# A change to a kernel

A Trainium2 kernel in Tile. Each change is traced through the code before it is run; then its result is given, and at the end why.

## The inputs

From the reference program:

~~~python
D_MODEL = 1024
BATCH = 1
SEQ = 2048
DEPTH = 2
DEC_BATCH = 8
DEC_SEQ = 16
PAST_LEN = 512
CHUNK = 64
N_MIXERS = 2
N_GDN = (DEPTH + 1) // 2
N_DIFF = DEPTH // 2
RMS_EPS = 1e-6
F32 = jnp.float32
GDN_HEADS = 8
GDN_DK = 128
GDN_DV = 128
GDN_QK_WIDTH = GDN_HEADS * GDN_DK
GDN_WIDTH = GDN_HEADS * GDN_DV
CONV_WIDTH = 4
GDN_CONV_CH = 2 * GDN_QK_WIDTH + GDN_WIDTH
GDN_IN = GDN_CONV_CH + GDN_WIDTH + 2 * GDN_HEADS
DIFF_HEADS = 8
DIFF_QK_DIM = 64
DIFF_V_DIM = 2 * DIFF_QK_DIM
DIFF_QK_WIDTH = DIFF_HEADS * 2 * DIFF_QK_DIM
DIFF_WIDTH = DIFF_HEADS * DIFF_V_DIM
DIFF_IN = 2 * DIFF_QK_WIDTH + 2 * DIFF_WIDTH
Q_BLOCK = 128
ROPE_THETA = 10000.0
kernel_name = "hybrid_gdn_diffattn_stream_step"
_drawn_inputs = setup_inputs
def setup_inputs(seed: int = 0) -> dict:
    key = jax.random.key(seed)
    ks = iter(jax.random.split(key, 32))
    def nrm(shape, s=1.0):
        return jax.random.normal(next(ks), shape, F32) * s
    def unif(shape, lo, hi):
        return jax.random.uniform(next(ks), shape, F32, lo, hi)
    dt = jnp.exp(unif((N_GDN, GDN_HEADS), math.log(1e-3), math.log(1e-1)))
    return {
        "x_prompt": nrm((BATCH, SEQ, D_MODEL)),
        "x_sample": nrm((DEC_BATCH, DEC_SEQ, D_MODEL)),
        "c_prompt": nrm((BATCH, D_MODEL)),
        "c_sample": nrm((DEC_BATCH, D_MODEL)),
        "state_gdn": nrm((N_GDN, DEC_BATCH, GDN_HEADS, GDN_DK, GDN_DV), 0.1),
        "cache_conv": nrm((N_GDN, DEC_BATCH, CONV_WIDTH - 1, GDN_CONV_CH)),
        "cache_k": nrm((N_DIFF, DEC_BATCH, PAST_LEN, DIFF_HEADS, 2 * DIFF_QK_DIM)),
        "cache_v": nrm((N_DIFF, DEC_BATCH, PAST_LEN, DIFF_HEADS, DIFF_V_DIM)),
        "norm_pre": 1.0 + nrm((DEPTH, D_MODEL), 0.02),
        "norm_post": 1.0 + nrm((DEPTH, D_MODEL), 0.02),
        "w_ada": nrm((DEPTH, D_MODEL, 3 * D_MODEL), 0.5 * D_MODEL ** -0.5),
        "b_ada": nrm((DEPTH, 3 * D_MODEL), 0.02),
        "w_in_gdn": nrm((N_GDN, D_MODEL, GDN_IN), D_MODEL ** -0.5),
        "conv_gdn": nrm((N_GDN, CONV_WIDTH, GDN_CONV_CH), CONV_WIDTH ** -0.5),
        "a_log_gdn": jnp.log(unif((N_GDN, GDN_HEADS), 1.0, 16.0)),
        "dt_bias_gdn": dt + jnp.log(-jnp.expm1(-dt)),
        "onorm_gdn": 1.0 + nrm((N_GDN, GDN_DV), 0.02),
        "w_out_gdn": nrm((N_GDN, GDN_WIDTH, D_MODEL), GDN_WIDTH ** -0.5),
        "w_in_diff": nrm((N_DIFF, D_MODEL, DIFF_IN), D_MODEL ** -0.5),
        "lam_q1": nrm((N_DIFF, DIFF_QK_DIM), 0.1),
        "lam_k1": nrm((N_DIFF, DIFF_QK_DIM), 0.1),
        "lam_q2": nrm((N_DIFF, DIFF_QK_DIM), 0.1),
        "lam_k2": nrm((N_DIFF, DIFF_QK_DIM), 0.1),
        "subln_diff": 1.0 + nrm((N_DIFF, DIFF_V_DIM), 0.02),
        "w_out_diff": nrm((N_DIFF, DIFF_WIDTH, D_MODEL), DIFF_WIDTH ** -0.5),
    }
def setup_inputs(seed=0):
    import zlib
    import numpy as np
    out = dict(_drawn_inputs(seed))
    spreads = {}
    factors = {'norm_post': 6.86,
     'onorm_gdn': 8.0,
     'lam_q1': 8.0,
     'lam_k1': 8.0,
     'lam_q2': 6.655,
     'lam_k2': 8.0,
     'subln_diff': 8.0}
    for name, (base, spread) in spreads.items():
        noise = np.random.default_rng([zlib.crc32(name.encode()), seed]).standard_normal(out[name].shape)
        drawn = base * np.exp(spread * noise) if base else spread * noise
        out[name] = jnp.asarray(drawn.astype(out[name].dtype))
    for name, factor in factors.items():
        out[name] = (out[name] * factor).astype(out[name].dtype)
    return out
~~~

## The kernel

This version passes the check below. Parts that the changes do not touch are left out, as marked.

~~~python
import math
from contextlib import ExitStack
import numpy as np
import concourse.bacc as bacc
import concourse.bass as bass
import concourse.tile as tile
from concourse import mybir
from concourse._compat import with_exitstack
from concourse.bass_utils import run_bass_kernel_spmd
F32 = mybir.dt.float32
F32R = mybir.dt.float32r
U32 = mybir.dt.uint32
# ... lines 13 to 15 left out
PSUM = bass.MemoryType.PSUM
DRAM = bass.MemoryType.DRAM
P = 128
# ... lines 19 to 30 left out
def _layout():
    off = 0
    for name, n in (("ident", 128), ("bmask", 8), ("eo", 2), ("sum4", 16), ("utri", 128), ("utri16", 128), ("blk16", 128),
                    ("lev", 64 * len(LEVELS)), ("half", 128), ("neg", 128), ("neg16", 128),
# ... lines 35 to 39 left out
def _constants():
# ... lines 41 to 56 left out
    for i, m in enumerate(LEVELS):
# ... lines 58 to 63 left out
    put("half", hm)
# ... lines 65 to 69 left out
def _rope_tables(seq):
    half = 32
    inv = np.float32(1.0) / (10000.0 ** (np.arange(half) / half)).astype(np.float32)
# ... lines 73 to 77 left out
class Weave:
# ... lines 79 to 93 left out
    def __init__(self, tc, kept):
# ... lines 95 to 103 left out
        self.places = {}
# ... lines 105 to 194 left out
    def spawn(self, gen, prio=0.0):
        t = dict(gen=gen, at=0.0, by=None, eng="pe", wait=None, take=None, prio=-prio, n=self.n)
        if self.cur:
            t["at"], t["by"] = self.cur["at"], self.cur["by"]
        self.n += 1
        self.streams.append(t)
    def phase(self):
        self.ev = {k: t for k, t in self.ev.items() if k[0] == "w"}
        self.places = {k: p for k, p in self.places.items() if k == (id(self.kept), "wz") or k[:2] in ("wq", "hT")}
    def done(self, key):
        self.ev[key] = self.cur["at"], self.cur["by"]
# ... lines 206 to 208 left out
    def tile(self, pool, shape, dtype, tag, bufs, eng="pe"):
        places = self.places.setdefault((id(pool), tag), [(0.0, None)] * bufs)
        k = yield Weave._Take(places, eng, range(bufs))
        t = pool.tile(shape, dtype, name=f"{tag}{k}", bufs=1)
        self.held[id(t)] = ([(places, k)], t)
        return t
    def hold(self, tiles, tag, eng="pe", among=None, span=1):
        places = self.places.setdefault(tag, [(0.0, None)] * len(tiles))
        k = yield Weave._Take(places, eng, among or range(len(tiles)))
        for i in range(1, span):
            yield Weave._Take(places, eng, (k + i,))
        self.held[id(tiles[k])] = ([(places, k + i) for i in range(span)], tiles[k])
        return tiles[k]
    def keep(self, tag, make, eng="pe"):
        places = self.places.setdefault(tag, [(0.0, None)])
        yield Weave._Take(places, eng, (0,))
        t = make()
        self.held[id(t)] = ([(places, 0)], t)
        return t
    def free(self, *tiles):
        for t in tiles:
            t = getattr(t, "t", t)
            for places, k in self.held.pop(id(t))[0]:
                assert places[k] is None
                places[k] = self.cur["at"], self.cur["by"]
    class _Take:
        def __init__(self, places, eng, among):
            self.places, self.eng, self.among = places, eng, among
        def free(self):
            return [k for k in self.among if self.places[k] is not None]
    def run(self):
        while self.streams:
            best, bk = None, None
            for t in self.streams:
# ... lines 243 to 247 left out
                if t["take"] is not None:
# ... lines 249 to 251 left out
                    r = max(r, min(self.when(t["take"].places[k], t["eng"]) for k in free))
# ... lines 253 to 262 left out
            if t["take"] is not None:
                p = t["take"].places
# ... lines 265 to 286 left out
def body(ctx, tc, I, O):
# ... lines 288 to 298 left out
    HALVES = [groups_of(first), groups_of(second)]
    where = {t: (gi, i) for half in HALVES for gi, ts in enumerate(half) for i, t in enumerate(ts)}
# ... lines 301 to 308 left out
    psB = ctx.enter_context(tc.tile_pool(name="psB", bufs=2, space=PSUM))
    turn = dict(A=0, B=0, st=0)
    W = Weave(tc, wpool)
    v, s, g, sy, pe = W.v, W.s, W.g, W.sy, W.pe
# ... lines 313 to 334 left out
    W.parts[wq.tensor.name] = 2 * KT * P
# ... lines 336 to 351 left out
    def bankB():
        turn["B"] ^= 1
        return psB.tile([P, 512], F32, name=f"bB{turn['B']}", bufs=1)
# ... lines 355 to 427 left out
    def vectors_in(ap):
# ... lines 429 to 437 left out
        for i, nm in enumerate(("lam_q1", "lam_k1", "lam_q2", "lam_k2")):
# ... lines 439 to 457 left out
    def load(key, w, ranges, kind):
# ... lines 459 to 465 left out
        def part(k, st, src):
# ... lines 467 to 477 left out
            if left[0] == 0:
                W.done(key)
# ... lines 480 to 490 left out
    def ada_load(key, l, f, hh, pool=None):
# ... lines 492 to 494 left out
        for k4 in range(0, KT, 4):
# ... lines 496 to 501 left out
            W.done(key + (k4,))
# ... lines 503 to 514 left out
    def ada_end(l, f, hh, bank, pa):
# ... lines 516 to 534 left out
        W.done(("w", "A", l, f, hh))
# ... lines 536 to 545 left out
    def hT_of(half, gi, eng="s"):
        n = len(HALVES[half][gi]) * P
        own = gi == len(HALVES[half]) - 1
        pool = tails[half] if own else hpool
        return (yield from W.keep(f"hT{gi}" + (f"_{half}" if own else ""), lambda: pool.tile(
# ... lines 551 to 565 left out
    def h_parts(l, half, gi, xs, pool):
        left = dict(x=KT, h=KT)
        hT = hTs[l, half, gi] = yield from hT_of(half, gi)
        for kt in range(KT):
            W.spawn(h_part(l, half, gi, kt, xs, hT, pool, left), 2)
    def h_part(l, half, gi, kt, xs, hT, pool, left):
        tiles = HALVES[half][gi]
# ... lines 573 to 576 left out
        ps = yield from W.tile(psB, [P, 512], F32, "bB", 2)
# ... lines 578 to 588 left out
        getattr(W, e).tensor_tensor(out=hT[:, 1, kt, 0:n], in0=ht[:, 0:n], in1=hT[:, 0, kt, 0:n].bitcast(F32),
                                    op=ALU.subtract)
        W.free(ht)
        left["h"] -= 1
        if left["h"] == 0:
            W.done(("w", "h", l, half, gi))
# ... lines 595 to 609 left out
            v.tensor_tensor(out=h3, in0=p3, in1=adaA[:, l, kt, 1:9, None].broadcast_to([P, NB, DS]), op=ALU.mult)
            v.tensor_tensor(out=h3, in0=h3, in1=adaB[:, l, kt, 1:9, None].broadcast_to([P, NB, DS]), op=ALU.add)
    def tok(hT, i):
        return lambda kt: (hT[:, 0, kt, i * P:(i + 1) * P], hT[:, 1, kt, i * P:(i + 1) * P])
    def out_loads(l, hi_):
        w = I[("w_out_gdn", "w_out_diff")[l]][0]
        return [(("w", "out", l, hi_, i), w, [(i * 256, 256)], k)
                for i, k in enumerate((("wide", 0, 2), (0, 2, "wide"))[l])]
    def start(half, pool, nx):
        xs = {}
        def rows(gi, t, left):
            yield from scale_rows(xs[t], pool)
            left.remove(t)
            if not left:
                yield from h_parts(0, half, gi, xs, pool)
        for gi, tiles in enumerate(HALVES[half]):
            left = set(tiles)
            for t in tiles:
                x = xs[t] = yield from W.tile(pool, [P, D], F32, "xn", nx, "sy")
                sy.dma_start(x, x_rows[t])
                W.spawn(rows(gi, t, left), 3)
    def first_start(pool):
        W.phase()
        todo = [("w", "ada", 0, f, hh) for hh in range(2) for f in (1, 0)]
        def ada():
            for i, x in enumerate(todo):
                yield from ada_load(x, *x[2:], pool)
                if i == 0:
                    W.spawn(start(0, pool, 8), 3)
        def apply():
            for x in todo:
                yield from ada_apply(x, *x[2:], lambda: W.tile(psA, [P, 512], F32, "bA", 2))
        W.spawn(ada(), 2)
        W.spawn(apply(), 3)
        def loads():
            yield (todo[-1] + (4,),)
            yield from load_all(gdn_loads(0)[:4])
        W.spawn(loads(), 0)
        W.run()
        W.ordered = False
    def turn_over(l, half, t, c0, n, o, z, bank, left):
        gi, i = where[t]
        gT = gTs[l, half, gi]
        dst = (slice(c0 // P, (c0 + n) // P), slice(i * P, (i + 1) * P))
        sy.dma_start(o[:, 0:n], og[l][t][:, c0:c0 + n])
        if z is not None:
            sy.dma_start(z[:, 0:n], zg[l][t][:, c0:c0 + n])
            e = W.either(n)
            yield e
            getattr(W, e).tensor_tensor(out=o[:, 0:n], in0=o[:, 0:n], in1=z[:, 0:n], op=ALU.mult)
            W.free(z)
        ps = yield from bank()
        for k in range(n // P):
            pe.transpose(ps[:, k * P:(k + 1) * P], o[:, k * P:(k + 1) * P], ident)
        W.free(o)
        p3 = ps[:, 0:n].rearrange("p (k c) -> p k c", c=P)
        yield "s"
        s.copy(gT[:, 0, dst[0], dst[1]], p3)
        yield "v"
        v.tensor_tensor(out=gT[:, 1, dst[0], dst[1]], in0=p3, in1=gT[:, 0, dst[0], dst[1]].bitcast(F32),
                        op=ALU.subtract)
        W.free(ps)
# ... lines 672 to 682 stand in the diff
                    z = None
                    if zg[l][t] is not None:
                        z = yield from places[1]()
                    W.spawn(turn_over(l, half, t, c0, min(step, D - c0), o, z, bank, left), 2)
    def out_proj(l, hi_, groups, pool, psO, ahead):
        W.phase()
# ... lines 689 to 694 stand in the diff
        banks = [bankA(), bankA()] + [psO.tile([P, 512], F32, name=f"bO{i}", bufs=1) for i in range(4)]
        cr = pool.tile([P, D], F32, name="crow", bufs=1)
        cs = pool.tile([P, D], F32, name="crows", bufs=1) if S_T in alltiles else None
        def new(shape, tag, bufs, eng):
            return W.tile(pool, shape, F32, tag, bufs, eng)
        def loads():
            yield from load_all(out_loads(l, hi_))
            yield from load(wkey(3), I[("w_out_gdn", "w_out_diff")[l]][0], [(768, 256)],
                            Wide(pool.tile([P, 2, KT, 256], F32R, name="wx", bufs=1)))
            yield from load_all(ahead)
        def projections():
            for t in alltiles:
                gi, i = where[t]
                yield ("w", "gT", l, t),
                gT = gTs[l, hi_, gi]
                halves = []
                for hh in range(2):
                    ps = yield from W.hold(banks, "A")
                    halves.append(ps)
                    for i2 in range(2):
                        key = wkey(2 * hh + i2)
                        yield (key,)
                        yield from mm3s(ps[:, i2 * 256:i2 * 256 + 256], tok(gT, i), slots[key].cols(0, 256))
                        if t == alltiles[-1] and 2 * hh + i2 < 3:
                            W.free(slots[key])
                        yield 0
                if t == groups[gi][-1]:
                    W.free(gT)
                W.spawn(residual(t, halves), 1)
                yield 0
        def residual(t, halves):
            gi = where[t][0]
            x = xs[t] = yield from new([P, D], "x", 3 if more else 5, "sy")
            sy.dma_start(x, x_rows[t] if l == 0 else x1d[t])
            ss = tiny.tile([P, 2], F32, name="ss2", bufs=4)
            for hh in range(2):
                yield "s"
                jk = pool.tile([P, 512], F32, name="jk", bufs=1)
                s.activation(out=jk, in_=halves[hh], func=AF.Square, accum_out=ss[:, hh:hh + 1])
            yield "v"
            sst = tiny.tile([P, 1], F32, name="sst")
            v.tensor_tensor(out=sst, in0=ss[:, 0:1], in1=ss[:, 1:2], op=ALU.add)
            yield "g"
            r = tiny.tile([P, 1], F32, name="rs")
            g.tensor_scalar(r, sst, 1.0 / D, EPS, op0=ALU.mult, op1=ALU.add)
            g.tensor_tensor(out=r, in0=r, in1=cpow[:, 0:1], op=ALU.pow)
# ... lines 741 to 747 stand in the diff
                yield e
                getattr(W, e).tensor_tensor(out=x[:, c], in0=x[:, c], in1=ro, op=ALU.add)
                W.free(ro)
            sy.dma_start(x1d[t] if l == 0 else y_rows[t], x)
            if l > 0:
                W.free(x)
                return
            yield from scale_rows(x, pool)
            left[gi] -= 1
            if left[gi] == 0:
                yield from h_parts(1, hi_, gi, xs, pool)
        def gates_in():
            yield "sy"
            sy.dma_start(cr, crow[l, 0:1].broadcast_to([P, D]))
            if cs is not None:
                for b in range(NB):
                    yield "sy"
# ... lines 765 to 770 stand in the diff
        W.run()
    def gdn_loads(hi_):
        return [(("w", "gdn", hi_, typ, h), w_gdn, [(typ * 1024 + h * P, P)], "narrow")
                for h in range(H) for typ in (1, 0, 2)]
    def mm3s(out, a, b, step=1):
        for kt in range(KT):
            ah, al = a(kt)
            bh, bl = b(kt)
            pe.matmul(out, ah, bh, start=kt == 0, stop=False)
            pe.matmul(out, ah, bl, start=False, stop=False)
            pe.matmul(out, al, bh, start=False, stop=kt == KT - 1)
            if kt % step == step - 1 and kt < KT - 1:
                yield 0
    def gdn_heads(hi_, tiles_of, pool, psC, psD, ahead):
        last = hi_ == len(HALVES) - 1
        NX, NWF, NE, NV, NK, NN = ((2, 2, 5, 1, 4, 4), (3, 2, 5, 1, 5, 5))[hi_]
        W.phase()
        NGr = len(tiles_of)
        first_tt = [sum(len(t) for t in tiles_of[:i]) for i in range(NGr)]
        banks = [bankB(), bankB()] + [p.tile([P, 512], F32, name=f"b{i}", bufs=1) for p in (psC, psD) for i in range(2)]
        def bank(eng="pe"):
            return W.hold(banks, "banks", eng)
        def new(shape, tag, bufs, eng):
            return W.tile(pool, shape, F32, tag, bufs, eng)
        if hi_ == 0:
            v.memset(tailsP, 0.0)
        U, gates = {}, {}
        h_in = [hTs[0, hi_, gi] for gi in range(NGr)]
        uses = [2] * NGr
        rows_left = {t: H + 4 for ts in tiles_of for t in ts}
        def used_h(gi):
            uses[gi] -= 1
            if uses[gi] == 0:
                W.free(h_in[gi])
# ... lines 805 to 811 stand in the diff
        for Y in Ys:
            g.memset(Y, 0.0)
        if hi_ == 0:
            for _, a in areas:
                for i in range(3):
                    sy.dma_start(a[2 * i:2 * i + 2, 0:4096].rearrange("t (p c) -> t p c", c=64),
                                      Ys[0].rearrange("p t c -> p (t c)")[:, 0:64])
        extras = [("w", "z", hi_, blk) for blk in range(4)]
        if hi_ == 0:
            extras[1:1] = [("w", "ada", 0, 2, hh) for hh in range(2)] + \
                [("w", "ada", 1, f, hh) for f in range(3) for hh in range(2)]
        def loads():
            yield from load_all(gdn_loads(hi_) + ahead[1:])
        def other_loads():
            for x in extras:
                if x[1] == "ada":
                    yield from ada_load(x, *x[2:])
                else:
                    yield from load(x, w_gdn, [(3072 + x[3] * WN, WN)], "wide")
            yield from load_all(ahead[:1])
        def others():
            for x in extras:
                if x[1] == "ada":
                    yield from ada_apply(x, *x[2:], bank)
                    continue
                yield (x,)
                for gi, tiles in enumerate(tiles_of):
                    for i, t in enumerate(tiles):
                        ps = yield from bank()
                        yield from mm3s(ps[:, 0:WN], tok(h_in[gi], i), slots[x].cols(0, WN))
                        W.spawn(gate_out(t, x[3], ps))
                        yield 0
                    if x == extras[-1]:
                        used_h(gi)
                W.free(slots[x])
        def projections():
            for h in range(H):
                for gi, tiles in enumerate(tiles_of):
                    n = len(tiles) * P
                    yield ("w", "h", 0, hi_, gi),
                    d = U[h, gi] = dict(left=len(tiles))
                    for typ in (1, 0, 2):
                        key = "w", "gdn", hi_, typ, h
                        yield (key,)
                        ps = yield from W.tile(psA, [P, 512], F32, "bA", 2)
                        yield from mm3s(ps[:, 0:n], slots[key].cols(0, P),
                                        lambda kt: (h_in[gi][:, 0, kt, 0:n], h_in[gi][:, 1, kt, 0:n]))
                        if gi == NGr - 1:
                            W.free(slots[key])
                        W.spawn(conv(h, gi, typ, ps, d), 1)
                        W.spawn((queries, keys, values)[typ](h, gi, d), 2)
                        yield 0
                    if h == H - 1:
                        used_h(gi)
        def cached():
            for c8 in range(0, 24, KT):
                t = yield from new([P, NB, P], "S0", 1, "sy")
                rows = t.rearrange("p b e -> p (b e)")[0:24]
                sy.dma_start(rows, I["cache_conv"][0].rearrange("b j c -> (b j) c")[:, c8 * P:(c8 + KT) * P])
                yield "pe"
                ps = yield from bank()
                for i in range(KT):
                    pe.transpose(ps[:, i * 24:(i + 1) * 24], rows[:, i * P:(i + 1) * P], ident[0:24, 0:24])
# ... lines 875 to 878 left out
            W.done(("cc",))
        def gate_columns():
            ab = pool.tile([P, MAXT, 2 * H], F32, name="ab", bufs=1)
            for gi, tiles in enumerate(tiles_of):
# ... lines 883 to 905 left out
        def gate_values(ab):
            alltiles = [t for ts in tiles_of for t in ts]
# ... lines 908 to 971 left out
            if sp < nt:
# ... lines 973 to 982 left out
                for i, src in enumerate((eG, neG)):
# ... lines 984 to 986 left out
            W.done(("gates",))
# ... lines 988 to 994 left out
        def conv(h, gi, typ, ps, d):
            tiles = tiles_of[gi]
# ... lines 997 to 1002 left out
            d[nm] = yield from new([P, 384], nm, NV if typ == 2 else NK, "s")
# ... lines 1004 to 1017 left out
            W.done(("tail", h, gi, typ))
# ... lines 1019 to 1039 left out
            W.done(("conv", h, gi, typ))
# ... lines 1041 to 1050 left out
        def keys(h, gi, d):
            tiles = tiles_of[gi]
# ... lines 1053 to 1062 left out
            W.done(("sq", h, gi))
            kd = d["kd"] = yield from new([P, 384], "kd", NK, "s")
# ... lines 1065 to 1081 left out
            W.done(("hn", h, gi))
# ... lines 1083 to 1086 left out
            W.done(("kd", h, gi))
        def decay(h, gi, d):
            tiles = tiles_of[gi]
# ... lines 1090 to 1099 left out
            W.done(("E", h, gi))
        def values(h, gi, d):
            nt = len(tiles_of[gi])
# ... lines 1103 to 1112 left out
            W.done(("nv", h, gi))
        def queries(h, gi, d):
            nt = len(tiles_of[gi])
# ... lines 1116 to 1127 left out
            W.done(("qk", h, gi))
# ... lines 1129 to 1136 left out
        def blocks(area, nl):
# ... lines 1138 to 1159 left out
            for m in (4, 8):
                def corner(a, s_, r, c):
                    return at(a, s_ * 2 * m * 17 + r * m * 16 + c * m, (16, m), (1, m))
                def product(A, B, out):
                    for i in range(8 // m):
                        v.tensor_tensor(out=at(T, i * m ** 3, (m * m, m), (m, m), (1, m)),
                                        in0=A[i][:, :, None, :].broadcast_to([nl, m, m, m]),
                                        in1=B[i].rearrange("p k c -> p c k")[:, None].broadcast_to([nl, m, m, m]),
# ... lines 1168 to 1178 left out
        def inverse(h, gi, d):
            nt = len(tiles_of[gi])
# ... lines 1181 to 1186 left out
            W.done(("xq", h, gi))
# ... lines 1188 to 1190 left out
            for e, r in enumerate((h0, h1)):
# ... lines 1192 to 1194 left out
            for e, r in enumerate((h0, h1)):
# ... lines 1196 to 1223 left out
            g.tensor_tensor(out=Wf[:, 0:nt].rearrange("p t (a c) -> p t a c", c=64),
                            in0=Wt[:, 0:nt, None, :].broadcast_to([P, nt, 2, 64]),
                            in1=C("half").rearrange("p (a c) -> p a c", c=64)[:, None].broadcast_to([P, nt, 2, 64]),
# ... lines 1227 to 1243 left out
            W.done(("inv", h, gi))
# ... lines 1245 to 1249 left out
        def scans():
            for h in range(H):
# ... lines 1252 to 1255 left out
                for gi, tiles in enumerate(tiles_of):
# ... lines 1257 to 1260 left out
                    for i, t in enumerate(tiles):
# ... lines 1262 to 1315 left out
        def normalize(h, gi, i, d, o):
# ... lines 1317 to 1326 left out
            sy.dma_start(og[0][tiles_of[gi][i]][:, h * P:(h + 1) * P], o)
            W.free(o)
            row_done(tiles_of[gi][i])
            d["norm"] -= 1
            if d["norm"] == 0:
                W.free(d["sm"])
        def scan_sample(h, gi, i, d):
            kd, nv = d["kd"], d["nv"]
            Q, Wf = d["E"][:, i], d["Wf"][:, i]
            c = slice(i * P, (i + 1) * P)
            kt_, qt_ = d["k"][:, c], d["q"][:, c]
            eo = gates["eo"]
            S0 = yield from new([P, NB, P], "S0", 1, "sy")
            sy.dma_start(S0, I["state_gdn"][0, :, h].rearrange("b k e -> k b e"))
            pc = yield from bank()
            for p_ in range(4):
                r = slice(32 * p_, 32 * p_ + 32)
                rhs = S0[:, 2 * p_:2 * p_ + 2, :].rearrange("p b e -> p (b e)")
                pe.matmul(pc[r, 0:256], kt_[:, r], rhs, start=True, stop=True)
            y = yield from new([P, P], "ys", 1, "v")
            for i2 in range(2):
                yield "v"
                v.scalar_tensor_tensor(out=y, in0=pc[:, i2 * P:(i2 + 1) * P], scalar=eo[:, 1, i2, h:h + 1],
                                       in1=nv[:, c] if i2 == 0 else y, op0=ALU.mult, op1=ALU.add)
            yield "pe"
            pe.matmul(pc[:, 256:384], Wf, y, start=True, stop=True)
            yield "v"
            r_ = y
            v.tensor_copy(r_, pc[:, 256:384])
            W.free(pc)
            po = yield from bank()
            for p_ in range(4):
                r = slice(32 * p_, 32 * p_ + 32)
                rhs = S0[:, 2 * p_:2 * p_ + 2, :].rearrange("p b e -> p (b e)")
                pe.matmul(po[r, 0:256], qt_[:, r], rhs, start=True, stop=True)
            pe.matmul(po[:, 256:384], Q, r_, start=True, stop=True)
            o = yield from new([P, P], "o", 3, "s")
            s.activation(out=o, in_=po[:, 256:384], func=AF.Copy, scale=-1.0)
            for i2 in range(2):
                yield "v"
                v.scalar_tensor_tensor(out=o, in0=po[:, i2 * P:(i2 + 1) * P], scalar=eo[:, 0, i2, h:h + 1],
                                       in1=o, op0=ALU.mult, op1=ALU.add)
            W.free(po)
            for pp in range(4):
                yield "g"
                rb = pool.tile([P, 2, P], F32, name="rb", bufs=1)
                g.tensor_tensor(out=rb, in0=r_[:, None, :].broadcast_to([P, 2, P]),
                                in1=C("bmask")[:, 2 * pp:2 * pp + 2, None].broadcast_to([P, 2, P]), op=ALU.mult)
                pd = yield from bank()
                pe.matmul(pd[:, 0:256], kd[:, c], rb.rearrange("p b e -> p (b e)"), start=True, stop=True)
                for b2 in range(2):
                    yield "v"
                    b = 2 * pp + b2
                    v.scalar_tensor_tensor(out=S0[:, b, :], in0=S0[:, b, :], scalar=gates["eGlS"][:, b, h:h + 1],
                                           in1=pd[:, b2 * P:(b2 + 1) * P], op0=ALU.mult, op1=ALU.add)
                W.free(pd)
            used(h, gi, i)
            W.free(y)
            sy.dma_start(O["state_gdn_sample"][0, :, h].rearrange("b k e -> k b e"), S0)
            W.free(S0)
            yield from normalize(h, gi, i, d, o)
        W.spawn(gate_columns(), 8)
        if hi_ == 0:
            W.spawn(cached(), 4)
        W.spawn(loads(), 6)
        W.spawn(other_loads(), 5.5)
# ... lines 1393 to 1399 stand in the diff
        if hi_ == 0:
            outs.append((24, cc, O["conv_sample"][0].rearrange("b j c -> (b j) c")))
        if hi_ == len(HALVES) - 1:
            outs.append((3, tailsP, O["conv_prompt"][0, 0]))
        for n, src, dst in outs:
            for c4 in range(6):
                ps = yield from bank()
                for i in range(4):
                    pe.transpose(ps[0:n, i * P:(i + 1) * P], src[:, c4 * 4 + i, :], ident)
                st = yield from W.tile(stg, [P, 2 * WN], F32, "st", 2, "v")
                v.tensor_copy(st[0:n, 0:512], ps[0:n, :])
                W.free(ps)
                sy.dma_start(dst[:, c4 * 512:(c4 + 1) * 512], st[0:n, 0:512])
                W.free(st)
                yield 0
    def diff_loads(hi_):
        kinds = ("wide", 0, 2)
        return [(("w", "diff", hi_, i, h), w_diff, [(c + h * P, P) for c in ((1024, 0), (2048, 3072))[i]],
                 kinds[(2 * h + i) % 3]) for h in range(H) for i in range(2)]
    def diff_heads(hi_, tiles_of, pool, psC, psD, ahead):
        alltiles = [t for ts in tiles_of for t in ts]
        prompt = [t for t in alltiles if t != S_T]
        pairs_of = [prompt[a:a + 2] for a in range(0, len(prompt), 2)]
        if S_T in alltiles:
            pairs_of.insert(1, [S_T])
        t0 = alltiles[0]
        last = hi_ == len(HALVES) - 1
        NKB, NPB, NSB = (5, 11, 0) if last else (3, 6, 6)
        W.phase()
        rows_left = {t: 3 * H if t == S_T else H for t in alltiles}
# ... lines 1430 to 1436 stand in the diff
        def new(shape, tag, bufs, eng, dtype=F32):
            return W.tile(pool, shape, dtype, tag, bufs, eng)
        if hi_ == 0:
            constants(pool, "comb", "comb")
        tb = pool.tile([P, MAXT, 64], F32, name="ropet", bufs=1)
        runs = [0] + [i for i in range(1, len(alltiles)) if alltiles[i] != alltiles[i - 1] + 1] + [len(alltiles)]
        for a, b in zip(runs, runs[1:]):
            rows = I["rope"][alltiles[a] * P:(alltiles[a] + b - a) * P, :]
            sy.dma_start(tb[:, a:b, :], rows.rearrange("(t p) c -> p t c", p=P))
        kp, vp, U = {}, {}, {}
        def loads():
            yield from load_all(diff_loads(hi_) + ahead)
        def past(h):
            for j in range(t0 // 4):
                kp[h, j] = yield from new([P, 2, 512], "kst", NKB, "g", F32R)
                g.dma_start(kp[h, j], kst_d[h][:, :, j * 512:(j + 1) * 512])
                vp[h, j] = yield from new([P, 4, P], "vpc", NKB, "sy")
                sy.dma_start(vp[h, j], v_d[h][4 * j:4 * j + 4].rearrange("j p e -> p j e"))
            W.done(("past", h))
        def projections():
            for h in range(H):
                if t0:
                    W.spawn(past(h), 4)
                for pair in pairs_of:
                    for kind, what in enumerate((rotate, drain)):
                        key = "w", "diff", hi_, kind, h
                        yield (key,)
                        ps = yield from W.tile(psA, [P, 512], F32, "bA", 2)
                        for k, t in enumerate(pair):
                            gi, i = where[t]
                            if h == 0:
                                yield ("w", "h", 1, hi_, gi),
                            yield from mm3s(ps[:, 256 * k:256 * k + 256], tok(hTs[1, hi_, gi], i),
                                            slots[key].cols(0, 256))
                            if t == alltiles[-1]:
                                W.free(slots[key])
                            if h == H - 1 and kind == 1 and t == tiles_of[gi][-1]:
                                W.free(hTs[1, hi_, gi])
                            if k == len(pair) - 1:
                                W.spawn(what(h, pair, ps), 1)
                            yield 0
        def rotate(h, pair, ps):
            t, n = pair[0], len(pair)
            i0 = alltiles.index(t)
            def heads(a):
                return a.rearrange("p t (a c) -> p t a c", c=32)[:, 0:n]
            r1 = yield from new([P, 2, 256], "r1", 2, "v")
            r2 = yield from new([P, 2, 256], "r2", 1, "v")
            p4, r14, r24 = heads(ps.rearrange("p (t c) -> p t c", c=256)), heads(r1), heads(r2)
            v.tensor_tensor(out=r14, in0=p4, in1=tb[:, i0:i0 + n, None, 0:32].broadcast_to([P, n, 8, 32]),
                            op=ALU.mult)
            for hf in range(2):
                v.tensor_tensor(out=r24[:, :, hf::2], in0=p4[:, :, 1 - hf::2],
                                in1=tb[:, i0:i0 + n, None, 32:64].broadcast_to([P, n, 4, 32]), op=ALU.mult)
            W.free(ps)
            yield "g"
            for hf in range(2):
                g.tensor_tensor(out=r14[:, :, hf::2], in0=r14[:, :, hf::2], in1=r24[:, :, hf::2],
                                op=ALU.add if hf else ALU.subtract)
            W.free(r2)
            if t == S_T:
                sy.dma_start(k_rows[t][:, h, :], r1[:, 0, 0:P])
# ... lines 1499 to 1503 left out
            if off == 0:
                kp[h, j] = yield from new([P, 2, 512], "kst", NKB, "s", F32R)
                W.done(("kpiece", h, j))
# ... lines 1507 to 1514 left out
            pk = yield from bank("B")
# ... lines 1516 to 1526 left out
            W.done(("k", h, t))
        def queries(h, pair, r1):
            for k, t in enumerate(pair):
# ... lines 1530 to 1536 left out
                pq = yield from bank("B")
# ... lines 1538 to 1546 left out
                W.done(("q", h, t))
        def rows_of(name, t, n, h):
            return O[name][0, 0, t * P:(t + n) * P, h, :].rearrange("(t p) d -> p t d", p=P)
        def drain(h, pair, ps):
# ... lines 1551 to 1555 left out
            else:
                if off == 0:
                    vp[h, j] = yield from new([P, 4, P], "vpc", NKB, "s")
                    W.done(("vpiece", h, j))
# ... lines 1560 to 1585 left out
            for x in pair:
                W.done(("v", h, x))
        def scores():
            for h in range(H):
                if t0:
                    yield ("past", h),
                for t in prompt:
# ... lines 1593 to 1600 left out
                    for j in range(npc):
                        w = min(512, nk - 512 * j)
                        for m in range(2):
                            p = d["p", m, j] = yield from new([P, 512], "p", NPB, "pe")
# ... lines 1605 to 1614 left out
        def expo(h, t, j, m, w, ps, p, d):
# ... lines 1616 to 1624 left out
            if d["left"] == 0:
                W.done(("exp", h, t))
# ... lines 1627 to 1657 left out
        def join(h, t, j, w, p1, p2, fj, end):
# ... lines 1659 to 1664 left out
            W.done(("a", h, t, j))
        def flip(h, t, d):
            for j in range(d["n"]):
# ... lines 1668 to 1670 left out
                pt = yield from bank("B")
# ... lines 1672 to 1681 left out
                W.done(("at", h, t, j))
# ... lines 1683 to 1724 left out
        def attend_sample(h, rot):
            pq = yield from bank("B")
# ... lines 1727 to 1739 left out
            def keys(gb, b4, e):
# ... lines 1741 to 1744 left out
                pt = yield from bank("B")
# ... lines 1746 to 1755 left out
                W.done(("kT", h, gb, b4))
            for gb in range(2):
# ... lines 1758 to 1769 left out
                    pe.matmul(ps[r, :], lq, e["kT", b4].rearrange("p j d -> p (j d)"), start=True, stop=True)
                    pe.matmul(ps2[r, 0:DS], lq, kTo[:, b * DS:(b + 1) * DS], start=True, stop=True)
                    W.free(e["kT", b4])
                yield "v"
                nm = pool.tile([P, 2], F32, name="snm", bufs=2)
                v.reduce_max(out=nm[:, 0:1], in_=ps, axis=AX.X, negate=True)
                v.reduce_max(out=nm[:, 1:2], in_=ps2[:, 0:DS], axis=AX.X, negate=True)
                nmm = pool.tile([P, 1], F32, name="snmm", bufs=2)
                v.tensor_tensor(out=nmm, in0=nm[:, 0:1], in1=nm[:, 1:2], op=ALU.min)
                zs = pool.tile([P, 2], F32, name="szs", bufs=2)
                p = yield from new([P, 4, P], "sp", NSB, "s")
                pf = p.rearrange("p j d -> p (j d)")
                p2 = pool.tile([P, DS], F32, name="p2s", bufs=1)
                s.activation(out=pf, in_=ps, func=AF.Exp, bias=nmm, accum_out=zs[:, 0:1])
                s.activation(out=p2, in_=ps2[:, 0:DS], func=AF.Exp, bias=nmm, accum_out=zs[:, 1:2])
                W.free(ps, ps2)
                yield "v"
                rz = pool.tile([P, 1], F32, name="srz", bufs=2)
                v.tensor_tensor(out=rz, in0=zs[:, 0:1], in1=zs[:, 1:2], op=ALU.add)
                v.reciprocal(rz, rz)
                v.tensor_tensor(out=rz, in0=rz, in1=combs, op=ALU.mult)
                cm = pool.tile([P, P], F32, name="cm", bufs=1)
                v.tensor_scalar(cm, C("comb"), rz, None, op0=ALU.mult)
                pa = yield from bank("B")
                for j in range(4):
                    pe.matmul(pa[:, j * P:(j + 1) * P], p[:, j, :], cm, start=True, stop=True)
                yield "v"
                at = p.rearrange("p j d -> p (j d)")
                v.tensor_copy(at, pa)
                W.free(pa)
                pa2 = yield from bank("B")
                pe.matmul(pa2[0:DS, 0:P], p2, cm, start=True, stop=True)
                yield "s"
                at2 = pool.tile([DS, P], F32, name="at2", bufs=1)
                s.copy(at2, pa2[0:DS, 0:P])
                W.free(pa2)
                yield ("v", h, S_T), "sy"
                vown = yield from new([DS, 4, P], "vown", 1, "sy")
                sy.dma_start(vown, vs_d[h].rearrange("(b q) e -> q b e", q=DS)[:, 4 * gb:4 * gb + 4])
                vrs = {}
                def rows(b4):
                    vr = yield from new([P, 4, P], "sp", NSB, "sy")
                    sy.dma_start(vr, I["cache_v"][0, 4 * gb + b4, :, h, :].rearrange("(j p) d -> p j d", p=P))
                    vrs[b4] = vr
                    W.done(("vr", h, gb, b4))
                for b4 in range(4):
                    W.spawn(rows(b4), 2)
                po = None
                for b4 in range(4):
                    yield ("vr", h, gb, b4),
                    if po is None:
                        po = yield from bank("D")
                    r = slice(32 * b4, 32 * b4 + 32)
                    for j in range(4):
                        pe.matmul(po[r, 0:P], at[:, j * P + 32 * b4:j * P + 32 * b4 + 32], vrs[b4][:, j, :],
                                  start=j == 0, stop=False)
                    pe.matmul(po[r, 0:P], at2[:, 32 * b4:32 * b4 + 32], vown[:, b4, :], start=False, stop=True)
                    W.free(vrs[b4])
                W.free(p, vown)
                W.spawn(finish(h, gb, po, None), 2)
                yield "pe"
            W.free(kTo, qbd)
        W.spawn(loads(), 7)
# ... lines 1833 to 1839 stand in the diff
                tc.tile_pool(name=f"l0d_{hi_}", bufs=2, space=PSUM, reuse_waits="tile") as psD, \
                tc.tile_pool(name=f"hd_{hi_}", bufs=2, reuse_waits="tile") as pool:
            gdn_heads(hi_, groups, pool, psC, psD, out_loads(0, hi_))
        with tc.tile_pool(name=f"o0_{hi_}", bufs=2, reuse_waits="tile") as pool, \
                tc.tile_pool(name=f"o0p_{hi_}", bufs=1, space=PSUM, reuse_waits="tile") as psO:
            out_proj(0, hi_, groups, pool, psO, diff_loads(hi_)[:3])
        with tc.tile_pool(name=f"l1_{hi_}", bufs=2, reuse_waits="tile") as pool, \
                tc.tile_pool(name=f"l1c_{hi_}", bufs=3, space=PSUM, reuse_waits="tile") as psC, \
                tc.tile_pool(name=f"l1d_{hi_}", bufs=1, space=PSUM, reuse_waits="tile") as psD:
            diff_heads(hi_, groups, pool, psC, psD, out_loads(1, hi_))
        more = hi_ + 1 < len(HALVES)
        if more:
            tails[hi_ + 1] = ctx.enter_context(tc.tile_pool(name=f"h_{hi_ + 1}", bufs=1, side="right",
                                                            reuse_waits="tile"))
        with tc.tile_pool(name=f"o1_{hi_}", bufs=2, reuse_waits="tile") as pool, \
                tc.tile_pool(name=f"o1p_{hi_}", bufs=1, space=PSUM, reuse_waits="tile") as psO:
            out_proj(1, hi_, groups, pool, psO, gdn_loads(hi_ + 1)[:4] if more else [])
    with tc.tile_pool(name="h_0", bufs=1) as tails[0]:
        with tc.tile_pool(name="vecs", bufs=1) as ap, tc.tile_pool(name="vecps", bufs=2, space=PSUM) as aps:
            with tc.tile_pool(name="adap", bufs=1) as ap_:
                adaptation_input(ap_, aps)
            rest = vectors_in(ap)
            with tc.tile_pool(name="n0", bufs=2, reuse_waits="tile") as pool:
                first_start(pool)
            vectors(ap, aps, *rest)
        layers(0, HALVES[0])
    for hi_ in range(1, len(HALVES)):
        layers(hi_, HALVES[hi_])
_INS = ("x_prompt", "x_sample", "c_prompt", "c_sample", "state_gdn", "cache_conv", "cache_k", "cache_v",
        "norm_pre", "norm_post", "w_ada", "b_ada", "w_in_gdn", "conv_gdn", "a_log_gdn", "dt_bias_gdn",
        "onorm_gdn", "w_out_gdn", "w_in_diff", "lam_q1", "lam_k1", "lam_q2", "lam_k2", "subln_diff", "w_out_diff")
def _outs(seq):
    return (("y_prompt", (1, seq, D)), ("y_sample", (NB, DS, D)), ("state_gdn_prompt", (1, 1, H, P, P)),
            ("conv_prompt", (1, 1, 3, 3 * D)), ("k_prompt", (1, 1, seq, H, P)), ("v_prompt", (1, 1, seq, H, P)),
            ("state_gdn_sample", (1, NB, H, P, P)), ("conv_sample", (1, NB, 3, 3 * D)),
            ("k_sample", (1, NB, DS, H, P)), ("v_sample", (1, NB, DS, H, P)))
def kernel(**inputs):
    seq = inputs["x_prompt"].shape[1]
    arrays = {k: np.ascontiguousarray(np.asarray(inputs[k])) for k in _INS}
    arrays["consts"] = _constants()
    arrays["rope"] = _rope_tables(seq)
    outs = _outs(seq)
    nc = bacc.Bacc("TRN2", target_bir_lowering=False, num_devices=1)
    I = {k: nc.dram_tensor(f"in_{k}_dram", a.shape, F32, kind="ExternalInput").ap() for k, a in arrays.items()}
    O = {k: nc.dram_tensor(f"out_{i}_dram", sh, F32, kind="ExternalOutput").ap() for i, (k, sh) in enumerate(outs)}
    with tile.TileContext(nc) as tc:
        body(tc, I, O)
    res = run_bass_kernel_spmd(nc, [{f"in_{k}_dram": a for k, a in arrays.items()}], core_ids=[0])
    r = res.results[0]
    return tuple(r[f"out_{i}_dram"] for i in range(len(outs)))
~~~

## The check

Each version is built for the chip and then run in the instruction-level simulator with its race detector on. The run must end, and the outputs must be finite and agree with the reference within bounds. A version can fail by a data race, a semaphore race, a deadlock, NaN or inf, wrong values, a read of memory that it has not written, or a refusal by the build. The simulator fills memory that was never written with NaN and refuses most reads of bytes that still belong to an earlier tile. Tile gives a tile its slot at its first write; tiles of one tag take their slots in the order in which the code first writes them, while other ready work may be reordered; a deadlock over slots is found when the kernel is built. The race detector takes semaphore waits and drains, with what follows from them, as order. Queue order serves between TensorE's matmuls and transposes, except in the row-tile case below; on another engine it does not order a compute instruction's write after an earlier compute instruction's read, whatever the distance. It also counts as data races, when nothing orders them, two engines on one PSUM bank and 32-partition quadrant, reads included; two matmuls from different row tiles of one tiling mode into one bank and quadrant; and two Pool instructions in which different Q7 cores both read or both write the same 16 partitions, the cores being counted from each operand's start partition. A wait on an engine's compute instruction covers its earlier compute instructions. Most reads of SBUF or PSUM bytes last written under another tensor's name are refused, padding included.

## Change 1, to the kernel above

~~~diff
--- before.py
+++ after.py
@@ -672,11 +672,11 @@
         left[0] -= n
         if left[0] == 0:
             W.done(("w", "gT", l, t))
-    def collect(l, half, step, places, bank):
-        for gi, tiles in enumerate(HALVES[half]):
+    def collect(l, half, groups, step, places, bank):
+        for gi in groups:
             gTs[l, half, gi] = yield from hT_of(half, gi)
-            for t in tiles:
-                yield ("rows", t), "sy"
+            for t in HALVES[half][gi]:
+                yield ("w", "rows", t), "sy"
                 left = [D]
                 for c0 in range(0, D, step):
                     o = yield from places[0]()
@@ -689,6 +689,7 @@
         alltiles = [t for ts in groups for t in ts]
         left = {gi: len(ts) for gi, ts in enumerate(groups)}
         more = l == 1 and hi_ + 1 < len(HALVES)
+        NR = 2 if more else 5
         xs = {}
         def wkey(i):
             return "w", "out", l, hi_, i
@@ -741,7 +742,7 @@
             gate = cs if t == S_T else cr
             for hh in range(2):
                 c = slice(hh * 512, hh * 512 + 512)
-                ro = yield from new([P, 512], "ro", 2, "v")
+                ro = yield from new([P, 512], "ro", NR, "v")
                 v.scalar_tensor_tensor(out=ro, in0=halves[hh], scalar=r, in1=gate[:, c], op0=ALU.mult, op1=ALU.mult)
                 W.free(halves[hh])
                 e = W.either(512)
@@ -765,6 +766,8 @@
                     sy.dma_start(cs[b * DS:(b + 1) * DS], crow[l, b + 1:b + 2].broadcast_to([DS, D]))
         W.spawn(loads(), 7)
         W.spawn(gates_in(), 0)
+        W.spawn(collect(l, hi_, range(len(groups) - 1, len(groups)), 512, [lambda: new([P, 512], "ro", NR, "sy")] * 2,
+                        lambda: W.tile(psB, [P, 512], F32, "bB", 2)), 1)
         if more:
             W.spawn(start(hi_ + 1, pool, 3), 1)
         W.spawn(projections(), 0)
@@ -805,7 +808,7 @@
         def row_done(t):
             rows_left[t] -= 1
             if rows_left[t] == 0:
-                W.done(("rows", t))
+                W.done(("w", "rows", t))
         constants(pool, "lev", "neg16")
         lev = C("lev").rearrange("p (l c) -> p l c", c=64)
         Ys = [pool.tile([P, 3, P], F32, name=f"Y{i}", bufs=1) for i in range(1 + hi_)]
@@ -1393,7 +1396,7 @@
         W.spawn(scans(), 5)
         W.spawn(projections(), 0)
         W.spawn(others(), -1)
-        W.spawn(collect(0, hi_, 384, [lambda: new([P, 384], "k", NK, "sy"), lambda: new([P, 384], "q", NK, "sy")], bank), 1)
+        W.spawn(collect(0, hi_, range(NGr - 1), 384, [lambda: new([P, 384], "k", NK, "sy"), lambda: new([P, 384], "q", NK, "sy")], bank), 1)
         W.run()
     def conv_outputs(hi_, bank):
         outs = []
@@ -1430,7 +1433,7 @@
         def row_done(t):
             rows_left[t] -= 1
             if rows_left[t] == 0:
-                W.done(("rows", t))
+                W.done(("w", "rows", t))
         def bank(which, eng="pe"):
             p, n = dict(B=(psB, 2), C=(psC, 3), D=(psD, 1))[which]
             return W.tile(p, [P, 512], F32, "b" + which, n, eng)
@@ -1833,7 +1836,7 @@
         W.spawn(scores(), 3)
         W.spawn(projections(), 0)
         W.spawn(conv_outputs(hi_, lambda: bank("B")), -1)
-        W.spawn(collect(1, hi_, 512, [lambda: new([P, 512], "p", NPB, "sy")] * 2, lambda: bank("B")), 1)
+        W.spawn(collect(1, hi_, range(len(tiles_of) - 1), 512, [lambda: new([P, 512], "p", NPB, "sy")] * 2, lambda: bank("B")), 1)
         W.run()
     def layers(hi_, groups):
         with tc.tile_pool(name=f"l0c_{hi_}", bufs=2, space=PSUM, reuse_waits="tile") as psC, \
~~~

### Trace

1. The diff in order.
   - `collect` gains `groups`, walks only those group indices, and waits for `("w", "rows", t)` where it waited for `("rows", t)`.
   - `out_proj` gains `NR = 2 if more else 5`, and the tag `ro` goes from 2 slots to `NR`.
   - `out_proj` spawns a `collect` for the last group, with `ro` as its buffers and psB `bB` as its bank.
   - `row_done` in `gdn_heads` sets `("w", "rows", t)`; its `collect` takes `range(NGr - 1)`.
   - `row_done` in `diff_heads` sets the same key `("w", "rows", t)`; its `collect` takes `range(len(tiles_of) - 1)`, buffers `p`, step 512.

2. Does the last group's `hT` place survive from the heads to `out_proj`? `phase` keeps places with `k[:2] in ("wq", "hT")`, and `keep` uses the string tag `hT{gi}_{half}`, so it does. In `gdn_heads` the tile is freed by `used_h` at the second use. In `diff_heads` it is freed by `W.free(hTs[1, hi_, gi])` at `h == H - 1`. `keep` in `out_proj` therefore finds it free.

3. Can the last group's `gT` collide with a later `hT`? `projections` waits for `("w", "gT", l, t)`, then frees `gT` at `t == groups[gi][-1]`, before `residual(t, halves)` is spawned. `h_parts(1, hi_, gi, ...)` asks for the place only when `left[gi] == 0`, which is later. In `out_proj(1, 0)` the `start` of half 1 uses `hT{gi}` or `hT{gi}_1`, never `hT{gi}_0`. That place has no rival.

4. Can `projections` read `gTs[l, hi_, gi]` before `collect` sets it? The wait on `("w", "gT", l, t)` comes first, and `turn_over` signals that only after `collect` has assigned the tile. This key carries `l`, so layer 0's event cannot stand in for layer 1's.

5. Can `ro` lock up with `NR = 2`? `collect` takes `o`, then perhaps `z`; `turn_over` frees `z` after the multiply and `o` after the transposes. `residual` takes one `ro`, needs only `yield e`, and frees it. If `collect` holds one and waits for the second, the other holder is a `residual` or an earlier `turn_over`, and both can end. For `turn_over` the bank is one of two `bB`, whose other user is `h_part`, printed as a take followed by work on its own `ht`; its release of the bank lies in lines left out. No cycle shows.

6. PSUM in `out_proj`: two `bankA`, four `bO`, two `bB`, so 8 banks of 2 KiB. `bB` was already taken by `h_part` here, so no bank is added. The transposes write [128, 128] blocks into four column ranges of a 512-column bank, and both copies read the whole of `ps[:, 0:n]`, which is written for n = 512.
   SBUF: three further `ro` tiles of 2 KiB per partition, or 6 KiB, where `more` is false. The total cannot be formed from the printed lines.

7. Now the event key. `phase` runs `self.ev = {k: t for k, t in self.ev.items() if k[0] == "w"}`. Formerly `("rows", t)` was dropped at each phase, so layer 1 began without it. The new key begins with `"w"` and stays. Does it name the layer? It does not: `("w", "rows", t)` is set by `gdn_heads` for layer 0 and by `diff_heads` for layer 1, with the same tile numbers `t`.

8. Following half 0: in `gdn_heads` every `t` has `rows_left[t] = H + 4 = 12`; after 12 calls `W.done(("w", "rows", t))` stores it. `out_proj(0, 0)` calls `W.phase()`, which keeps it, as its last-group `collect` needs. `diff_heads(0)` calls `W.phase()`, which keeps it again. Nothing printed removes it. `collect(1, 0, ...)` in `diff_heads` then yields `("w", "rows", t)`, and the key is in `ev` before the first attention head runs. The test of a wait lies in left-out lines, but `done` stores one entry per key with no count, and the other `"w"` keys carry their layer or half, or the load they name.

9. Does something else hold `collect` back in `diff_heads`? Its first step is `hT_of(half, gi)`, which must wait until `hTs[1, hi_, gi]` is freed. That happens in `projections` at `h == H - 1 and kind == 1 and t == tiles_of[gi][-1]`, that is at head 7 of the group's last tile. So heads 0 to 6 may be stored by then, wholly or in part.
   Is head 7 stored by then? The free stands before `W.spawn(what(h, pair, ps), 1)`. With kind 1 that is `drain`, which alone signals `("v", h, x)` for that pair. The values of head 7 for the group's last tile have not left PSUM when the place becomes free. Its product with V, `finish` and the store to `og[1][t]` all come afterwards.

10. What is emitted next? `collect` needs a `p` slot (`NPB` is 6, or 11 in the last half), then `turn_over` issues `sy.dma_start(o[:, 0:n], og[l][t][:, c0:c0 + n])`. For step 512 the trips are c0 = 0 (heads 0 to 3) and c0 = 512 (heads 4 to 7). The second trip reads columns 896 to 1023, head 7's. The `p` slots are shared with `scores`, which delays some trips, but a slot shortage is no wait for the rows. The weave takes ready work by time and priority; for a group of a few tiles the reads go out while attention for head 7, and probably for earlier heads, is still to be emitted.

11. Would Tile repair that order? It derives dependencies from the order in which instructions are traced. A read traced before the store is made to precede it, as a write after a read, so there is no race; the read simply sees what is there. `og[1][t]` is indexed by layer and by tile, and its allocation is in left-out lines. Taken as its own DRAM buffer per layer, those columns have never been written, and the simulator holds NaN there.

12. The other uses of the key: `gdn_heads` is the first to set each `t`, and the second half has other tiles, so layer 0 is sound. The last group's `collect` in `out_proj(1, ...)` runs after `W.run()` of `diff_heads` has finished all streams, so its stale event does no harm. Only the earlier groups of layer 1 are hit, provided a half has more than one group; the tags `hT{gi}` in `hpool` and the `range(len(tiles_of) - 1)` of the change presuppose that.

13. Weighing: the stale key lets layer 1's `collect` load rows of `og[1][t]` before head 7, and perhaps others, are stored. That is met in half 0 of `diff_heads`. The forecast is a read of never-written memory. The same fault may be reported as NaN once the loaded rows are multiplied or transposed, or as wrong values if the buffer held older data.

Verdict before the run: it reads memory that it has not written, or goes out of bounds (chance of passing: 5 in 100).

### Result

The version produced NaN or inf.

~~~text
NonfiniteError: og1_0_96 has 16384 nan elements, 25%
~~~

## Trying a fix

Steps 7 to 10 found it: the key lacks the layer. `og1_0_96` is likely layer 1's `og[1][0]`; 16384 = 128 x 128, one head's columns, is 25% of a 128 x 512 trip of `collect`, as step 10's unstored head 7 would give.

~~~diff
--- before.py
+++ after.py
@@ -677,5 +677,5 @@
             gTs[l, half, gi] = yield from hT_of(half, gi)
             for t in HALVES[half][gi]:
-                yield ("w", "rows", t), "sy"
+                yield ("w", "rows", l, t), "sy"
                 left = [D]
                 for c0 in range(0, D, step):
@@ -809,5 +809,5 @@
             rows_left[t] -= 1
             if rows_left[t] == 0:
-                W.done(("w", "rows", t))
+                W.done(("w", "rows", 0, t))
         constants(pool, "lev", "neg16")
         lev = C("lev").rearrange("p (l c) -> p l c", c=64)
@@ -1434,5 +1434,5 @@
             rows_left[t] -= 1
             if rows_left[t] == 0:
-                W.done(("w", "rows", t))
+                W.done(("w", "rows", 1, t))
         def bank(which, eng="pe"):
             p, n = dict(B=(psB, 2), C=(psC, 3), D=(psD, 1))[which]
~~~

Layer 1's `collect` now waits for the `row_done` calls of `diff_heads`, while the leading "w" still carries each event into `out_proj`. No tile or bank is added, and the failing version had already been built, so space should hold. The changed emission order could still expose a slot deadlock or a fault in the last group's `collect` in `out_proj`, but none is visible in the printed lines. Chance of passing: 90 in 100.

The patched version passed the check.

The patched version passed, which bears out the missing layer as the fault; it was not run on a chip. The patch cures the order: each layer's `collect` waits for its own rows. It gives up nothing the change set out to do, and no other key shows the slip in the printed lines. No run tested a hunk alone. Reading `og1_0_96` as `og[1][0]` is a guess at left-out lines, marked "likely".

## Why change 1 failed

The deciding rule is the code's own event filter: `phase` keeps every key with `k[0] == "w"`, so such a key has to name all that tells its uses apart. Before the change `("rows", t)` lacked `"w"`, and each `phase` dropped it. A chip would be harmed: the load stands before the store in the program, so it would fetch whatever DRAM held (not run).

The trace in hindsight. Steps 7 to 11 hold and decide the case. The run reported NaN, which step 13 gave as an alternative, but not at the place that step 13 named for it. The message names `og1_0_96`, likely the DRAM source of the load, and not the loaded rows "once the loaded rows are multiplied or transposed".

If `og1_0_96` is `og[1][0]`, the result settles step 11's doubt about `og[1][t]`: the missing columns were unwritten, not old layer 0 data. It also fits step 9's reading that earlier heads may be stored by then, since only one head of four was missing in the read reported. The pass of the patched version shows that the slot, bank and space questions of steps 5 and 6 hid no second fault that the check finds. Steps 5, 8, 11 and 12 rested partly on left-out lines: the release of `h_part`'s bank, the test of a wait, the allocation of `og`, and the grouping of tiles.

To carry over. When an event key is renamed so that it outlives a phase reset, check that the key tells apart all the uses that set and await it, here the layers, because a leftover event lets a later wait pass at once.
